# A change to a kernel

A Trainium2 kernel in raw Bass. Each change is traced through the code before it is run; then its result is given, and at the end why.

## The inputs

From the reference program:

~~~python
D_MODEL = 1024
BATCH = 1
SEQ = 256
DEPTH = 1
ROPE_THETA = 500000.0
NORM_EPS = 1e-6
BLOCK_Q = 128
MLA_HEADS = 8
MLA_NOPE_DIM = 64
MLA_ROPE_DIM = 32
MLA_QK_DIM = MLA_NOPE_DIM + MLA_ROPE_DIM
MLA_V_DIM = 64
MLA_Q_RANK = 384
MLA_KV_RANK = 256
MLA_WIDTH = MLA_HEADS * MLA_V_DIM
DIFF_HEADS = 4
DIFF_HEAD_DIM = 64
DIFF_V_DIM = 2 * DIFF_HEAD_DIM
DIFF_ROT_DIM = DIFF_HEAD_DIM // 4
DIFF_QK_WIDTH = DIFF_HEADS * 2 * DIFF_HEAD_DIM
DIFF_WIDTH = DIFF_HEADS * DIFF_V_DIM
N_BRANCHES = 2
IN_SIZES = (MLA_Q_RANK, MLA_KV_RANK, MLA_ROPE_DIM, DIFF_QK_WIDTH, DIFF_QK_WIDTH, DIFF_WIDTH, N_BRANCHES * D_MODEL)
IN_WIDTH = MLA_Q_RANK + MLA_KV_RANK + MLA_ROPE_DIM + 2 * DIFF_QK_WIDTH + DIFF_WIDTH + N_BRANCHES * D_MODEL
FFN_HIDDEN = ((-(-8 * D_MODEL // 3) + 255) // 256) * 256
GRID_W = 64
CTX_LEN = 256
D_MIX = D_MODEL
D_POOL = D_MIX // 2
POOL_WINDOWS = (2, 4, 8, 16)
POOL_GW = D_POOL // len(POOL_WINDOWS)
D_ATTN = D_MIX - D_POOL
NA_HEADS = 8
NA_KH_MAX = 8
def setup_inputs(seed=0):
    out = dict(first_inputs(seed))
    for name, value in second_inputs(seed + 1).items():
        if name != "x":
            out[name + "_2"] = value
    return out
def setup_inputs(seed=0):
    import zlib
    import numpy as np
    out = dict(_drawn_inputs(seed))
    spreads = {}
    factors = {'norm_mix_g': 2.706,
     'b_gate': 2.768,
     'mla_q_norm_g': 8.0,
     'mla_kv_norm_g': 8.0,
     'diff_lambda_k1': 8.0,
     'diff_lambda_q2': 8.0,
     'diff_subln_g': 5.108,
     'norm_ffn_g': 3.403,
     'ada_b_2': 4.395,
     'norm1_g_2': 4.705,
     'pool_scale_2': 2.796,
     'na_rpb_2': 8.0,
     'norm2_g_2': 8.6}
    for name, (base, spread) in spreads.items():
        noise = np.random.default_rng([zlib.crc32(name.encode()), seed]).standard_normal(out[name].shape)
        drawn = base * np.exp(spread * noise) if base else spread * noise
        out[name] = jnp.asarray(drawn.astype(out[name].dtype))
    for name, factor in factors.items():
        out[name] = (out[name] * factor).astype(out[name].dtype)
    return out
~~~

## The kernel

This version passes the check below. Parts that the changes do not touch are left out, as marked.

~~~python
import math
import numpy as np
import concourse.bass as bass
from concourse import mybir
from concourse.alu_op_type import AluOpType as ALU
F32 = mybir.dt.float32
F32R = mybir.dt.float32r
U32 = mybir.dt.uint32
I32 = mybir.dt.int32
BF16 = mybir.dt.bfloat16
ACT = mybir.ActivationFunctionType
AXX = mybir.AxisListType.X
P = 128
# ... lines 14 to 30 left out
PE_H, NKEYS, TOPK = 8, 128, 16
# ... lines 32 to 40 left out
K_IDENT, K_ONES, K_IOTA, K_MASK, K_FREQ = 0, 128, 256, 384, 640
HALF_M, HALF_D = ROPE // 2, DIFF_ROT // 2
N_FREQ = HALF_M + HALF_D
N_CONST = K_FREQ + N_FREQ
RING_SLOTS = 5
BLOCK = 1024
SLOT = 2 * BLOCK
POOL_SHARE = dict(early=-4, early_G=2, ctx_in2=1, w_gate=2, w_up=2, down=2, wq=1)
AHEAD = 3
UNIT = 256
HID_BUFS = 3
ADA_FIRST_BUFS, ADA_BUFS = 3, 4
SELECT_ORDER = "HDHHDHHDHHDHEDEEDEEDEEDEEDEE"
EARLY_BESIDE_G = 21
CTX_UNIT = 8
G_WORDS = NKEYS * T
SBUF_BASE = 16512
OFF = dict(
    gates_T=0, dq=4096, dk=5120, dv=6144, lat=7168, qm=8512, kv=10048, km=12096, lat_hi=13632, lat_lo=14912,
    qm_T=16192, km_T=18240, dq_T=20288, dk_T=21312, o_mla=22336, o_diff=23360,
    xres=24384, xs=26432, score_bufs=26432, prob_T=28480, rope_tmp=29504, rope=30016, small=30304, posi=52288, turns=52296,
    oa_hi=7168, oa_lo=8192, ob_hi=9216, ob_lo=10240, merged=16192, merged_hi=12096, merged_lo=14144,
    c_rows=30688, ada_junk=(51520, 52344), gate_diag=4096, ada_bufs=(47104, 48128, 49152, 0, 1024, 2048, 3072),
# ... lines 64 to 70 stand in the diff
class Events:
    def __init__(self, sem, order=None):
        self.sem, self.count, self.fixed = sem, 0, order is not None
        self.number = {key: n + 1 for n, key in enumerate(order or ())}
    def at(self, *key):
        return self.sem, self.number[key]
    def inc(self, *key):
        self.count += 1
        if self.fixed:
            assert self.number[key] == self.count, (key, self.count)
        else:
            self.number[key] = self.count
        return self.sem, 1
class Waits:
    def __init__(self, eng):
        self.eng, self.passed = eng, {}
    def wait_ge(self, sem, value):
        if value > self.passed.get(id(sem), 0):
            self.eng.wait_ge(sem, value)
            self.passed[id(sem)] = value
# ... lines 91 to 104 left out
TG = 4
N_G = T // TG
# ... lines 107 to 120 left out
    def plain(key, src, kc, n, before=0):
# ... lines 122 to 162 left out
    for at in range(N_UNITS + V_LAG):
# ... lines 164 to 206 left out
def build(nc, a, out, parked_x, parked_g2, parked_units):
    from contextlib import ExitStack
    ctx = ExitStack()
    with ctx:
        sem = lambda name: ctx.enter_context(nc.semaphore(name))
        def place(name, words, dt=F32, offset=None):
            o = OFF[name] if offset is None else offset
            return nc.alloc_sbuf_tensor_at("sb_" + name, [P, words], dt, offset=SBUF_BASE + 4 * o)[:, :]
# ... lines 215 to 260 left out
        banks = [ctx.enter_context(nc.psum_tensor(f"bank{i}", [P, 512], F32)) for i in range(8)]
        bank_full = [sem(f"bank{b}_full") for b in range(8)]
        bank_free = [sem(f"bank{b}_free") for b in range(8)]
        use_of, n_used, idle_banks = {}, [0] * 8, list(range(8))
        def psum(*key):
            return banks[use_of[key][0]]
        def full(*key):
            b, n = use_of[key]
            return bank_full[b], n + 1
        def freed(*key):
            b, n = use_of[key]
            return bank_free[b], n + 1
        def fills(*key):
            return bank_full[use_of[key][0]], 1
        def gives(*key):
            return bank_free[use_of[key][0]], 1
        NORMS = ("x", "ffn", "ctx", "mix", "peer")
        SHIFTED = ("ctx", "mix", "peer")
        pairs_of = lambda names, n=NT: [(s, t) for s in names for t in range(n)]
        units = [("ffn", u) for u in range(N_FFN)] + [("peer", at) for at in range(N_UNITS)]
        att_items = [("causal", i) for i in range(32)] + [("na", i) for i in range(16)]
        squared = Events(sem("squared"))
        rms_done = Events(sem("rms_done"), pairs_of(("x",)) + [("lat", 0), ("lat", 1), ("lat", 2), ("lat", 3), ("od", 0)]
                          + pairs_of(("ffn", "ctx", "mid", "mix", "peer", "end")))
        mean_done = Events(sem("mean_done"))
        scaled = [Events(sem(f"scaled{t}"), pairs_of(NORMS, 2)) for t in range(NT)]
        chunk_lo = Events(sem("chunk_lo"), pairs_of(SHIFTED, 4))
        normed = Events(sem("normed"), pairs_of(("mid", "end")))
        hi_out = Events(sem("hi_out"))
# ... lines 290 to 296 stand in the diff
        rope_done = Events(sem("rope_done"), pairs_of(("kpe", "dq", "dk", "qm")))
        km_nope = Events(sem("km_nope"), [(t,) for t in range(NT)])
        km_pe = Events(sem("km_pe"), [(t,) for t in range(NT)])
        att_max, att_exp, att_inv = (Events(sem(n), att_items) for n in ("att_max", "att_exp", "att_inv"))
        od_mixed = Events(sem("od_mixed"), [(h, qb) for h in range(DIFF_H) for qb in range(NT)])
        od_scaled = Events(sem("od_scaled"), [(t, h) for t in range(NT) for h in range(DIFF_H)])
        gate_open = Events(sem("gate_open"))
        merged_sum, merged_lo = (Events(sem(n), [(j,) for j in range(4)]) for n in ("merged_sum", "merged_lo"))
        ada_done = Events(sem("ada_done"), ADA_STEPS)
        mod_done = Events(sem("mod_done"), [(n,) for n in ("csh1", "csc1", "sh1", "sc1", "sh2", "sc2")])
        hid_gated = Events(sem("hid_gated"), units[N_FFN:])
        hid_hi = Events(sem("hid_hi"))
        hid_lo = Events(sem("hid_lo"), units)
        x5_pool, x5_dve = (Events(sem(n), [(t,) for t in range(NT)]) for n in ("x5_pool", "x5_dve"))
        best_done = Events(sem("best_done"))
        cand_done = Events(sem("cand_done"), [(h,) for h in range(PE_H)])
        places_eq = Events(sem("places_eq"))
        places_done = Events(sem("places_done"), [(h,) for h in range(PE_H - 1)])
        picked = Events(sem("picked"), [(h,) for h in range(PE_H)] + [("weight",)])
        top_exp, top_sub = Events(sem("top_exp")), Events(sem("top_sub"), [()])
        hot_eq, hot_done = Events(sem("hot_eq"), [(q,) for q in range(N_G)]), Events(sem("hot_done"), [(q,) for q in range(N_G)])
        x6_pool = Events(sem("x6_pool"), [(t,) for t in range(NT)])
# ... lines 319 to 326 left out
        act_self, dve_self, pool_self = (Events(sem(f"{n}_self")) for n in ("act", "dve", "pool"))
        const, cols, stat, pick_T = place("const", N_CONST), place("cols", N_COLS), place("stat", 490), place("pick_T", 3 * T)
        xres, posi = place("xres", NT * D), place("posi", NT, I32)
# ... lines 330 to 341 left out
        iota = const[:, K_IOTA:K_IOTA + P]
# ... lines 343 to 360 left out
        rope_w, rope_tmp, turns = place("rope", 6 * nf), place("rope_tmp", 512), place("turns", nf, I32)
# ... lines 362 to 402 left out
        ctx_T = pair("ctx", DC)
        zx, zc = token_buf("zx", 2048), token_buf("zc", 1024)
        band = place("band", 2048)
        bands = band.rearrange("p (k g t) -> p k g t", k=NT, g=4)
        pool_w = place("pool_w", 512)
        q_T, k_T, kc_T = (by_chunk(place(n, 1024)) for n in ("q_T", "k_T", "kc_T"))
        attn = token_buf("attn", 512)
        pooled_T = by_chunk(place("pooled_T", 1024))
        gated = place("gated", 1024)
        pq_T = by_chunk(place("pq_T", 4096))
        keys_T = place("keys_T", 2048)
        TW = 2 * NT
        s_all = place("s", 4096).rearrange("p (h g n) -> p h g n", h=PE_H, g=TW)
        s_work = place("s_work", 512).rearrange("p (g n) -> p g n", g=TW)
        v12 = place("v12", 512).rearrange("p (h t w k) -> p h t w k", h=PE_H, t=NT, w=2)
        i12 = place("i12", 512, U32).rearrange("p (h g k) -> p h g k", h=PE_H, g=TW)
        i12f = place("i12f", 512).rearrange("p (h g k) -> p h g k", h=PE_H, g=TW)
        cand = place("cand", 4096).rearrange("p (h t k) -> p h t k", h=PE_H, t=NT)
        cand_work = place("cand_work", 512).rearrange("p (t k) -> p t k", t=NT)
# ... lines 422 to 429 stand in the diff
        weight = place("weight", 256).rearrange("p (t h k) -> p t h k", t=NT, h=PE_H)
        best, total16, inv16 = (stat_col(NT * PE_H) for _ in range(3))
        iota16 = iota[:, 0:TOPK]
        early_buf = [place(f"early{i}", 512, F32, o) for i, o in enumerate(OFF["early"])]
        Gw = place("G", G_WORDS)
        Gv = by_chunk(Gw)
        pT = pick_T.rearrange("p (w t) -> p w t", w=3)
        hot = [place(f"hot{i}", 1024, F32, OFF["hid"] + 1024 * i).rearrange("p (w t n) -> p w t n", w=2, n=P) for i in range(HOT_BUFS)]
        end_i, end_g2_i, end_g_i = span["end_x",][0], span["end_g2",][0], span["end_g",][0]
        end_tmp = Gw[:, 2048:4096].rearrange("p (t d) -> p t d", t=NT)
        HEADS_1 = (("qm", qm, qm_T, [(h * MLA_QK, MLA_QK) for h in range(MLA_H)]),
                   ("km", km, km_T, [(h * MLA_QK, MLA_QK) for h in range(MLA_H)]),
                   ("dq", dq, dq_T, [(h * P, P) for h in range(DIFF_H)]),
                   ("dk", dk, dk_T, [(h * P, P) for h in range(DIFF_H)]))
        HEADS_2 = {"kc": (zc, 0, kc_T), "q": (zx, 512, q_T), "k": (zx, 1024, k_T)}
        causal = []
        for h in range(MLA_H):
            for qb in range(NT):
                causal.append(dict(q=qm_T[0:MLA_QK, h, qb * P:(qb + 1) * P], k=km_T[0:MLA_QK, h, 0:(qb + 1) * P], n=(qb + 1) * P, scale=MLA_QK ** -0.5,
# ... lines 449 to 463 left out
        def tensor_program(e):
            pe = Waits(e)
            def take(*key):
                b = idle_banks.pop(0)
                use_of[key] = (b, n_used[b])
                n_used[b] += 1
                if n_used[b] > 1:
                    pe.wait_ge(bank_free[b], n_used[b] - 1)
                return banks[b]
            def give(*key):
                idle_banks.append(use_of[key][0])
            def norm_turns(stage):
                for c2 in range(DC // 2):
                    bank = take("norm", stage, c2)
# ... lines 478 to 484 left out
                    ins.then_inc(*fills("norm", stage, c2))
                    give("norm", stage, c2)
            def token_panel(key, x, ready):
                first_i, last_i = span[key][0], span[key][-1]
                n = plan[first_i].n
                opened = [take(key, t) for t in range(NT)]
                k0 = 0
                for i in span[key]:
# ... lines 493 to 500 left out
                    for t in range(NT):
                        for k in range(kb):
                            ins = e.matmul(opened[t][:, 0:n], x.hi[:, k0 + k, t * P:(t + 1) * P], lo[:, k, :], start=False, stop=i == last_i and k == kb - 1)
                        if i == last_i:
                            ins.then_inc(*fills(key, t))
# ... lines 506 to 510 left out
                for t in range(NT):
                    give(key, t)
            def feature_panel(key, x, ready):
                first_i, last_i = span[key][0], span[key][-1]
                bank = take(key)
# ... lines 516 to 534 left out
                ins.then_inc(*fills(key))
                release[last_i] = [full(key)]
                give(key)
            def whole(steps):
                for _ in steps:
                    pass
            def rows_onto(acc, key, unit, first, last):
                i0 = span[key][0]
                hid = hid_pair[unit[1] % HID_BUFS]
                for half_ in range(2):
# ... lines 545 to 554 left out
                    for t in range(NT):
                        for k in range(2):
                            ins = e.matmul(psum(acc, 2 * half_ + t)[:, :], hid.hi[:, k, t * P:(t + 1) * P], lo[:, k, :], start=False, stop=last and k == 1)
                        if last:
                            ins.then_inc(*fills(acc, 2 * half_ + t))
# ... lines 560 to 564 left out
            def head_turns(name, src, dst_blocks, *after):
                for i0 in range(0, len(dst_blocks), 2):
                    bank = take(name, i0)
# ... lines 568 to 572 left out
                    ins.then_inc(*fills(name, i0))
                    give(name, i0)
            norm_turns("x")
            xn = act_chunks("x")
            for j in range(2):
                whole(token_panel(("lat", j), act_T, xn))
            for j in range(3):
                whole(token_panel(("d", j), act_T, xn))
                if j == 1:
                    for c in range(5):
                        bank = take("latT", c)
# ... lines 584 to 586 left out
                        ins.then_inc(*fills("latT", c))
                        give("latT", c)
            lat_in = [freed("latT", c) for c in range(5)]
            for j in range(2):
                whole(token_panel(("uq", j), lat_T.part(0, 3), lat_in[0:3]))
            for j in range(2):
                whole(token_panel(("ukv", j), lat_T.part(3, 2), lat_in[3:5]))
            for j in range(2):
                whole(feature_panel(("gate", j), act_T, xn))
# ... lines 596 to 606 left out
            for what, i in CAUSAL_ORDER:
                it = causal[min(i, N_CAUSAL - 1)]
                kc = it["n"] // P
                if what == "scores":
                    bank = take("causal", "scores", i)
# ... lines 612 to 614 left out
                    e.matmul(bank[:, 0:it["n"]], it["q"], it["k"], start=True, stop=True).then_inc(*fills("causal", "scores", i))
                    give("causal", "scores", i)
                elif what == "turn":
                    bank = take("causal", "turn", i)
# ... lines 619 to 621 left out
                    ins.then_inc(*fills("causal", "turn", i))
                    give("causal", "turn", i)
                elif what == "values":
                    bank = take("causal", "values", i)
# ... lines 626 to 634 left out
                    ins.then_inc(*fills("causal", "values", i))
                    give("causal", "values", i)
# ... lines 637 to 639 left out
            for j in range(4):
                whole(feature_panel(("b_mla", j), oa_T, oa_in))
            head_turns("ob", o_diff, [(c * P, P) for c in range(4)], od_scaled.at(1, DIFF_H - 1))
            ob_in = [freed("ob", 0)] * 2 + [freed("ob", 2)] * 2
            for j in range(4):
                whole(feature_panel(("b_diff", j), ob_T, ob_in))
            for j in range(2):
                whole(token_panel(("w_out", j), merged_T, [merged_lo.at(c // 2) for c in range(DC)]))
            norm_turns("ffn")
            hn = act_chunks("ffn")
            for b in range(4):
                take("ffn_acc", b)
            def gate_row(name):
                for half_ in range(2):
                    bank = take(name, half_)
                    pe.wait_ge(*gate_diag.at(name))
                    e.matmul(bank[:, :], ones, diag[:, half_ * 512:(half_ + 1) * 512], start=True, stop=True).then_inc(*fills(name, half_))
                    give(name, half_)
            for u in range(N_FFN + 1):
                if u < N_FFN:
                    whole(feature_panel(("w_gate", u), act_T, hn))
                    if u == 4:
                        gate_row("g1")
                    whole(feature_panel(("w_up", u), act_T, hn))
# ... lines 664 to 667 left out
            for b in range(4):
                give("ffn_acc", b)
            hc = act_chunks("ctx")
            for j in (2, 3):
                whole(token_panel(("ctx_in2", j), ctx_T, hc))
# ... lines 673 to 676 left out
            for j in (1, 2, 3):
# ... lines 678 to 682 left out
                whole(steps)
                if j == 2:
                    head_turns("q", zx, [(512 + c, n) for c, n in blocks4], freed(("in2", 1), 0), freed(("in2", 1), 1))
            def pooled_group(g):
                bank = take("pool", g)
# ... lines 688 to 692 left out
                ins.then_inc(*fills("pool", g))
                give("pool", g)
                bank2 = take("pool_w", g)
                pe.wait_ge(pool_w_in, 16)
                pe.wait_ge(*freed("pool", g))
                e.matmul(bank2[:, 0:T], pool_w[:, g * P:(g + 1) * P], pooled_T[:, g, :], start=True, stop=True).then_inc(*fills("pool_w", g))
                give("pool_w", g)
# ... lines 700 to 710 left out
            for what, i in NA_ORDER:
                h, qb, lo = i // NT, i % NT, i // NT % 2 * 64
                if what == "scores":
                    q = q_T[lo:lo + 64, h // 2, qb * P:(qb + 1) * P]
                    for part, kk in enumerate((k_T, kc_T)):
                        bank = take("na", "scores", i, part)
# ... lines 717 to 719 left out
                        e.matmul(bank[:, 0:T], q, kk[lo:lo + 64, h // 2, :], start=True, stop=True).then_inc(*fills("na", "scores", i, part))
                    for part in range(2):
                        give("na", "scores", i, part)
                elif what == "turn":
                    bank = take("na", "turn", i)
# ... lines 725 to 727 left out
                    ins.then_inc(*fills("na", "turn", i))
                    give("na", "turn", i)
                elif what == "values":
                    bank = take("na", "values", i)
                    pe.wait_ge(*freed("na", "turn", i))
                    for t in range(NT):
                        pe.wait_ge(*freed(("in2", 3), t))
                        pe.wait_ge(*freed(("ctx_in2", 3), t))
                    o = h // 2 * P
                    vals = [zx[:, k, 1536 + o:1536 + o + P] for k in range(NT)] + [zc[:, k, 512 + o:512 + o + P] for k in range(NT)]
                    for k in range(4):
                        ins = e.matmul(bank[:, 0:P], pt_ring[i % 2][:, k * P:(k + 1) * P], vals[k], start=k == 0, stop=k == 3)
                    ins.then_inc(*fills("na", "values", i))
                    give("na", "values", i)
                elif what == "beside":
                    next(beside, None)
            head_turns("mixa", attn, blocks4, freed("na", "values", N_NA - 1))
            mix_in = [freed("pool_w", g) for g in range(4)] + [freed("mixa", 0)] * 2 + [freed("mixa", 2)] * 2
            for j in range(2):
# ... lines 747 to 752 stand in the diff
                pe.wait_ge(keys_in, 16)
                for t in range(NT):
                    for w in range(2):
                        o, c = (2 * t + w) * P, 2 * h + w
                        ins = e.matmul(bank[:, o:o + P], pq_T[:, c, t * P:(t + 1) * P], keys_T[:, c * P:(c + 1) * P], start=True, stop=True)
                ins.then_inc(*fills("s", h))
                give("s", h)
            n_h = n_e = 0
            for what in SELECT_ORDER:
                if what == "H":
                    panel = feature_panel(("wq", n_h), act_T, h2)
                    next(panel)
                    if n_h > 1:
                        key_scores(n_h - 1)
                    whole(panel)
                    if n_h == 0:
                        key_scores(0)
                    n_h += 1
                elif what == "E":
# ... lines 772 to 775 left out
                    whole(panel)
                    n_e += 1
            early_panel = None
            for what, n, b in expert_matrix_order():
                if what == "u":
                    if b == 0:
                        early_panel = feature_panel(("uT", n), act_T, h2)
                    next(early_panel, None)
                elif what == "picks":
                    for t in range(NT):
                        bank = take("picks", t)
                        pe.wait_ge(*picked.at(PE_H - 1))
                        pe.wait_ge(*picked.at("weight"))
                        for w, src in enumerate((pick[:, 2 * t], pick[:, 2 * t + 1], weight[:, t])):
                            ins = e.transpose(bank[:, w * P:(w + 1) * P], src.rearrange("p h k -> p (h k)"), ident)
                        ins.then_inc(*fills("picks", t))
                        give("picks", t)
                else:
                    bank, h = take("G", n), hot[n % HOT_BUFS]
                    pe.wait_ge(*hot_done.at(n))
                    for j in range(TG):
# ... lines 797 to 802 stand in the diff
                if at < N_UNITS and UNIT_ORDER[at] >= EARLY:
                    whole(feature_panel(("uT", UNIT_ORDER[at]), act_T, h2))
                if at >= V_LAG:
                    v = at - V_LAG
                    rows_onto("peer_acc", ("v", v), ("peer", v), v == 0, v == N_UNITS - 1)
        hid_used = {}
        def scalar_program(e):
            act = Waits(e)
            done_hi = [0]
            let_go = set()
            def hi_until(key, n=None):
                end = min(span[key][-1 if n is None else n] + AHEAD, len(plan) - 1)
                while done_hi[0] <= end:
                    i = done_hi[0]
                    if i >= R and not plan[i - R].split and i - R not in let_go:
                        break
                    done_hi[0] += 1
                    if plan[i].split:
                        act.wait_ge(*in_slot(i))
                        e.activation(flat_of(i, "hi"), flat_of(i, "raw"), ACT.Copy).then_inc(hi_done[i % R], 1)
# ... lines 823 to 836 left out
            def norm_out(stage, gain, shift=None, gain_ready=()):
                for c2 in range(DC // 2):
# ... lines 839 to 847 left out
                    else:
# ... lines 849 to 854 left out
                        ins.then_inc(*gives("norm", stage, c2))
            def copy_out(dst, src, *key):
                act.wait_ge(*full(*key))
                e.activation(dst, src, ACT.Copy).then_inc(*gives(*key))
# ... lines 859 to 921 left out
            for what, i in CAUSAL_ORDER:
# ... lines 923 to 931 left out
                elif what == "values":
# ... lines 933 to 942 left out
                    e.activation(dst, psum("causal", "values", i)[:, it["part"]], ACT.Copy, scale=inv_of[i % 4]).then_inc(*gives("causal", "values", i))
# ... lines 944 to 963 left out
            for u in range(N_FFN + 1):
                if u < N_FFN:
# ... lines 966 to 970 left out
                    e.activation(hid_raw[i], by_chunk(psum(("w_gate", u))[:, :]), ACT.Silu).then_inc(*gives(("w_gate", u)))
# ... lines 972 to 1023 left out
            for what, i in NA_ORDER:
                h, qb, lo = i // NT, i % NT, i // NT % 2 * 64
                buf = sb_ring[i % 4]
                if what == "scores":
# ... lines 1028 to 1030 left out
                    e.activation(buf[:, T:2 * T], psum("na", "scores", i, 1)[:, 0:T], ACT.Copy, scale=NA_SCALE).then_inc(*gives("na", "scores", i, 1))
# ... lines 1032 to 1040 left out
                elif what == "values":
                    act.wait_ge(*att_inv.at("na", i))
                    act.wait_ge(*full("na", "values", i))
                    e.activation(attn[:, qb, h * 64:(h + 1) * 64], psum("na", "values", i)[:, lo:lo + 64], ACT.Copy, scale=inv_of[i % 4]).then_inc(*gives("na", "values", i))
# ... lines 1045 to 1053 left out
            def early_out(u):
# ... lines 1055 to 1057 left out
                e.activation(by_chunk(early_buf[b]), by_chunk(psum(("uT", u))[:, :]), ACT.Gelu).then_inc(*gives(("uT", u)))
# ... lines 1059 to 1061 left out
            for what in SELECT_ORDER:
                if what == "H":
                    hi_until(("wq", n_h))
                    copy_out(pq_T[:, 2 * n_h:2 * n_h + 2, :], by_chunk(psum(("wq", n_h))[:, :]), ("wq", n_h))
                    copy_out(s_all[:, n_h], psum("s", n_h)[:, :].rearrange("p (g n) -> p g n", g=TW), "s", n_h)
# ... lines 1067 to 1071 left out
                else:
                    if n_d == PE_H:
                        act.wait_ge(*top_sub.at())
                        e.activation(topv, topv, ACT.Exp).then_inc(*top_exp.inc())
                    n_d += 1
            order = list(expert_matrix_order())
            for at in range(len(order) + G_LATER):
                if at < len(order) and order[at][0] == "u":
                    hi_until(("uT", order[at][1]), order[at][2])
                elif at < len(order) and order[at][0] == "G":
                    q = order[at][1]
                    act.wait_ge(*hot_eq.at(q))
                    for j in range(TG):
                        h = hot[q % HOT_BUFS][:, 1, j, :]
                        ins = e.activation(h, h, ACT.Copy, scale=pT[:, 2, q * TG + j:q * TG + j + 1])
                    ins.then_inc(*hot_done.inc(q))
                if at >= G_LATER:
                    what, n, b = order[at - G_LATER]
                    if what == "G":
# ... lines 1091 to 1096 left out
                        copy_out(Gv[:, :, n * TG:(n + 1) * TG], psum("G", n)[:, :].rearrange("p (t i) -> p i t", t=TG), "G", n)
                    elif b == 1:
                        early_out(n)
            for at in range(N_UNITS + V_LAG):
                if at < N_UNITS:
                    i, u = at % HID_BUFS, UNIT_ORDER[at]
                    if u >= EARLY:
# ... lines 1104 to 1107 left out
                        e.activation(hid_raw[i], by_chunk(psum(("uT", u))[:, :]), ACT.Gelu).then_inc(*gives(("uT", u)))
# ... lines 1109 to 1121 left out
        x6_dve = Events(sem("x6_dve"), [(t,) for t in range(NT)])
        def vector_program(e):
# ... lines 1124 to 1136 left out
            def own(ins):
                ins.then_inc(*dve_self.inc())
                dve.wait_ge(*dve_self.at())
# ... lines 1140 to 1149 left out
            def mod_columns(name):
# ... lines 1151 to 1153 left out
                if "sc" in name:
                    own(ins)
                    ins = e.scalar_tensor_tensor(mcol[name], mcol[name], 1.0, col("norm2_g" if name == "sc2" else "norm1_g", 0, DC), ALU.add, ALU.mult)
                if name in ("g1", "g2"):
                    own(ins)
# ... lines 1159 to 1168 left out
            def squares(stage, t, src, junk):
                own(e.tensor_tensor_reduce(junk, src, src, 1.0, 0.0, ALU.mult, ALU.add, rms[stage, t][0]))
# ... lines 1171 to 1182 left out
            def norm_lo(stage, gain=None, dst=None):
                dst = act_T if dst is None else dst
                for c2 in range(DC // 2):
                    if gain is not None:
# ... lines 1187 to 1190 left out
                        ins.then_inc(*gives("norm", stage, c2))
                    else:
# ... lines 1193 to 1195 left out
                        own(e.tensor_copy(to.hi, v))
                        e.tensor_tensor(to.lo, v, to.hi.bitcast(F32), ALU.subtract).then_inc(*chunk_lo.inc(stage, c2))
            def copy_out(dst, src, *key):
                dve.wait_ge(*full(*key))
                e.tensor_copy(dst, src).then_inc(*gives(*key))
# ... lines 1201 to 1204 left out
            def pair_lo(name, i0, dst):
                dve.wait_ge(*hi_out.at(name, i0))
                e.tensor_tensor(dst.lo, by_chunk(psum(name, i0)[:, :]), dst.hi.bitcast(F32), ALU.subtract).then_inc(*gives(name, i0))
# ... lines 1208 to 1220 left out
            own(e.tensor_copy(posf, posi))
            dve.wait_ge(const_in, 16)
            for t in range(NT):
                own(e.tensor_scalar(ang[:, t * N_FREQ:(t + 1) * N_FREQ], freq, posf[:, t:t + 1], None, ALU.mult))
# ... lines 1225 to 1228 left out
            own(e.tensor_scalar(turns, ang, 1.0 / two_pi, None, ALU.mult))
            own(e.tensor_copy(nturn, turns))
            own(e.scalar_tensor_tensor(red, nturn, -c1, ang, ALU.mult, ALU.add))
            for c in (c2, c3):
                own(e.scalar_tensor_tensor(red, nturn, -c, red, ALU.mult, ALU.add))
            def wrapped(v):
                own(e.tensor_scalar(tmp, v, math.pi, -two_pi, ALU.is_gt, ALU.mult))
                own(e.tensor_tensor(v, v, tmp, ALU.add))
                own(e.tensor_scalar(tmp, v, -math.pi, two_pi, ALU.is_lt, ALU.mult))
                own(e.tensor_tensor(v, v, tmp, ALU.add))
# ... lines 1239 to 1241 left out
            own(e.tensor_scalar(ang, red, math.pi / 2, None, ALU.add))
            wrapped(ang).then_inc(*angle.inc("cos"))
            dve.wait_ge(lam_in, 16)
            for i in range(2):
                ins = e.tensor_tensor_reduce(lam_junk, lam_rows[:, 2 * i * DIFF_D:(2 * i + 1) * DIFF_D], lam_rows[:, (2 * i + 1) * DIFF_D:(2 * i + 2) * DIFF_D],
                                             1.0, 0.0, ALU.mult, ALU.add, lam_s[:, i:i + 1])
                if i == 0:
                    own(ins)
            ins.then_inc(*lam_step.inc("dots"))
            dve.wait_ge(*lam_exp.at())
            own(e.tensor_scalar(lam_neg, lam_e[:, 1:2], -LAMBDA_INIT, None, ALU.add))
            e.tensor_tensor(lam_neg, lam_neg, lam_e[:, 0:1], ALU.subtract).then_inc(*lam_step.inc("minus"))
            take_ada("lat", 1)
            for j, dst in enumerate((dq, dk, dv)):
# ... lines 1256 to 1269 left out
                if j == 1:
                    for c in range(5):
                        dve.wait_ge(*hi_out.at("latT", c))
                        g = cols[:, COLS["q_norm_g"][0] + c:COLS["q_norm_g"][0] + c + 1]
                        e.scalar_tensor_tensor(lat_T.lo[:, c, :], psum("latT", c)[:, 0:T], g, lat_T.hi[:, c, :].bitcast(F32), ALU.mult, ALU.subtract).then_inc(*gives("latT", c))
# ... lines 1275 to 1314 left out
            for what, i in CAUSAL_ORDER:
                it = causal[min(i, N_CAUSAL - 1)]
                buf = sb_ring[i % 4][:, 0:it["n"]]
                if what == "scores":
                    dve.wait_ge(*(full("causal", "turn", i - 4) if i >= 4 else full("norm", "x", DC // 2 - 1)))
                    dve.wait_ge(*full("causal", "scores", i))
                    e.scalar_tensor_tensor(buf, psum("causal", "scores", i)[:, 0:it["n"]], it["scale"], mask[:, 2 * P - it["n"]:2 * P], ALU.mult, ALU.add).then_inc(*gives("causal", "scores", i))
# ... lines 1322 to 1338 left out
            for t in range(NT):
                for h in range(DIFF_H):
                    v = o_diff[:, t, h * P:(h + 1) * P]
                    dve.wait_ge(*od_mixed.at(h, t))
                    own(e.tensor_tensor_reduce(rope_tmp[:, 256:384], v, v, 1.0, 0.0, ALU.mult, ALU.add, tot[:, t * DIFF_H + h:t * DIFF_H + h + 1]))
            mean_of("od", 0, DIFF_V)
            dve.wait_ge(*rms_done.at("od", 0))
            own(e.tensor_scalar(r, r, 1.0 - LAMBDA_INIT, None, ALU.mult))
# ... lines 1347 to 1351 left out
            for j in range(4):
# ... lines 1353 to 1355 left out
                e.tensor_tensor(merged[:, 2 * j:2 * j + 2, :], by_chunk(psum(("b_mla", j))[:, :]), gates_T[:, 2 * j:2 * j + 2, :], ALU.mult).then_inc(*gives(("b_mla", j)))
# ... lines 1357 to 1359 left out
            for j in range(4):
# ... lines 1361 to 1364 left out
                e.tensor_tensor(gb, by_chunk(psum(("b_diff", j))[:, :]), gb, ALU.mult).then_inc(*gives(("b_diff", j)))
# ... lines 1366 to 1371 left out
            for j in range(2):
                lo_until(("w_out", j))
                for t in range(NT):
                    v = xr[:, t, 512 * j:512 * (j + 1)]
                    dve.wait_ge(*full(("w_out", j), t))
                    e.tensor_tensor(v, psum(("w_out", j), t)[:, :], v, ALU.add).then_inc(*gives(("w_out", j), t))
# ... lines 1378 to 1399 left out
            for u in range(N_FFN + 1):
                if u < N_FFN:
# ... lines 1402 to 1411 left out
                    e.tensor_tensor(hid_raw[i], by_chunk(psum(("w_up", u))[:, :]), hid_raw[i], ALU.mult).then_inc(*gives(("w_up", u)))
# ... lines 1413 to 1423 left out
            for half_ in range(2):
                for t in range(NT):
                    v = xr[:, t, half_ * 512:(half_ + 1) * 512]
                    dve.wait_ge(*full("ffn_acc", 2 * half_ + t))
                    e.tensor_tensor(v, psum("ffn_acc", 2 * half_ + t)[:, :], v, ALU.add).then_inc(*gives("ffn_acc", 2 * half_ + t))
# ... lines 1429 to 1438 left out
                    e.scalar_tensor_tensor(xv[:, t, :], xv[:, t, :], rms[stage, t][2], cut_of(gain_i, "full")[:, 0, :], ALU.mult, ALU.mult).then_inc(*normed.inc(stage, t))
# ... lines 1440 to 1465 left out
            def beside_na():
# ... lines 1467 to 1475 left out
                for g in range(4):
# ... lines 1477 to 1479 left out
                    e.scalar_tensor_tensor(act_T.lo[:, g, :], psum("pool_w", g)[:, 0:T], col("pool_scale", g), act_T.hi[:, g, :].bitcast(F32), ALU.mult, ALU.subtract).then_inc(*gives("pool_w", g))
# ... lines 1481 to 1485 left out
            for what, i in NA_ORDER:
                h, qb = i // NT, i % NT
                buf = sb_ring[i % 4]
                if what == "scores":
# ... lines 1490 to 1495 left out
                    e.scalar_tensor_tensor(buf[:, 0:T], psum("na", "scores", i, 0)[:, 0:T], NA_SCALE, cut_of(blk, "full")[:, 0, o:o + T], ALU.mult, ALU.add).then_inc(*gives("na", "scores", i, 0))
# ... lines 1497 to 1513 left out
            for j in range(2):
                lo_until(("w_out2", j))
                c = slice(512 * j, 512 * (j + 1))
                for t in range(NT):
# ... lines 1518 to 1522 left out
                    dve.wait_ge(*full(("w_out2", j), t))
                    e.tensor_tensor(g, psum(("w_out2", j), t)[:, :], g1row[:, c], ALU.mult).then_inc(*gives(("w_out2", j), t))
                    if j == 1:
                        dve.wait_ge(*freed(("w_out2", 1), t))
                        e.tensor_tensor(xr[:, t, c], g, xr[:, t, c], ALU.add).then_inc(*x5_dve.inc(t))
            norm_both("peer", xr, [x5_pool.at(1), x5_dve.at(1)], [full("na", "turn", N_NA - 1)])
            norm_lo("peer")
            def top16(rows):
                for x, _, vals, _ in rows:
                    ins = e.max(vals[:, 0:8], x)
                own(ins)
                for x, work, vals, _ in rows:
                    ins = e.match_replace(work, vals[:, 0:8], x, LOWEST)
                ins.then_inc(*dve_self.inc())
                for x, _, vals, idx in rows:
                    e.max_index(idx[:, 0:8], vals[:, 0:8], x)
                dve.wait_ge(*dve_self.at())
                for _, work, vals, _ in rows:
                    ins = e.max(vals[:, 8:16], work)
                own(ins)
# ... lines 1543 to 1553 stand in the diff
                own(top16([(cand[:, h, t, :], cand_work[:, t, :], topv[:, NT * h + t, :], topi[:, NT * h + t, :]) for t in range(NT)]))
                ti = topi[:, NT * h:NT * (h + 1), :]
                each = lambda c, n: c.unsqueeze(1).to_broadcast([P, n, TOPK])
                e.tensor_tensor(ab[:, h, :, 0, :], ti, each(four, NT), ALU.logical_shift_right)
                own(e.tensor_tensor(ab[:, h, :, 1, :], ti, each(fifteen, NT), ALU.bitwise_and))
                own(e.tensor_tensor(abf[:, h], ab[:, h].rearrange("p t w k -> p (t w) k"), each(nought, TW), ALU.add))
# ... lines 1560 to 1566 stand in the diff
            def sum_places(h):
                if h < PE_H - 1:
                    dve.wait_ge(*places_done.at(h))
                e.tensor_reduce(pick[:, :, h, :], eq[:, h % 2], AXX, ALU.add).then_inc(*picked.inc(h))
            dve.wait_ge(*x5_pool.at(1))
            n_h = n_d = n_e = 0
            for what in SELECT_ORDER:
                if what == "H":
                    lo_until(("wq", n_h))
                    n_h += 1
                elif what == "E":
                    lo_until(("uT", n_e))
                    n_e += 1
                else:
                    h = n_d
                    if h < PE_H:
                        best_keys(h)
                    if h >= 2:
                        sum_places(h - 2)
                    if h >= 1:
                        best_pairs(h - 1)
                        if h == PE_H:
                            own(e.tensor_copy(best, topv[:, :, 0]))
                            e.tensor_tensor(topv, topv, best.unsqueeze(2).to_broadcast([P, NT * PE_H, TOPK]), ALU.subtract).then_inc(*top_sub.inc())
                        match_places(h - 1)
                    n_d += 1
            sum_places(PE_H - 1)
            dve.wait_ge(*top_exp.at())
            own(e.tensor_reduce(total16, topv, AXX, ALU.add))
            own(e.reciprocal(inv16, total16))
            e.tensor_tensor(weight.rearrange("p t h k -> p h t k"), topv.rearrange("p (h t) k -> p h t k", t=NT),
                            inv16.rearrange("p (h t) -> p h t", t=NT).unsqueeze(3).to_broadcast([P, PE_H, NT, TOPK]), ALU.mult).then_inc(*picked.inc("weight"))
            for what, n, b in expert_matrix_order():
                if what == "u":
                    lo_until(("uT", n), b, 1)
                elif what == "picks":
                    for t in range(NT):
                        copy_out(pT[:, :, t * P:(t + 1) * P], psum("picks", t)[:, 0:3 * P].rearrange("p (w t) -> p w t", w=3), "picks", t)
                    for t in range(NT):
                        dve.wait_ge(*freed("picks", t))
                else:
                    h = hot[n % HOT_BUFS]
# ... lines 1609 to 1616 stand in the diff
                    i, u = at % HID_BUFS, UNIT_ORDER[at]
                    if u >= EARLY:
                        lo_until(("uT", u))
                        dve.wait_ge(*freed(("uT", u)))
                    else:
                        n_loaded[i] += 1
                        dve.wait_ge(hid_in[i], 16 * n_loaded[i])
                    dve.wait_ge(*freed("G", N_G - 1))
                    e.tensor_tensor(hid_raw[i], hid_raw[i], Gv[:, 2 * u:2 * u + 2, :], ALU.mult).then_inc(*hid_gated.inc("peer", at))
                    hid_left(("peer", at), i)
                if at >= V_LAG:
                    lo_until(("v", at - V_LAG))
            x6, g2 = cut_of(end_i, "full"), cut_of(end_g2_i, "full")
            dve.wait_ge(*in_slot(end_g2_i))
            dve.wait_ge(*in_slot(end_i))
            for half_ in range(2):
                c = slice(half_ * 512, (half_ + 1) * 512)
                for t in range(NT):
                    n = 2 * half_ + t
                    g = Gw[:, n * 512:(n + 1) * 512]
                    dve.wait_ge(*full("peer_acc", n))
                    e.tensor_tensor(g, psum("peer_acc", n)[:, :], g2[:, 0, c], ALU.mult).then_inc(*gives("peer_acc", n))
# ... lines 1639 to 1644 left out
        def pool_program(e):
# ... lines 1646 to 1658 left out
            def inverse_rms(stage, t):
# ... lines 1660 to 1662 left out
                e.tensor_tensor(r, mean, half if n == 1 else half.to_broadcast([P, n]), ALU.pow).then_inc(*rms_done.inc(stage, t))
            def rope(name, v, c0, heads, stride, half_n, f0, *ready):
                for w in ready:
                    pool.wait_ge(*w)
                pool.wait_ge(*trig.at("cos"))
                for t in range(NT):
                    w = v[:, t, 0:heads * stride].rearrange("p (h s) -> p h s", s=stride)
                    x1, x2 = w[:, :, c0:c0 + half_n], w[:, :, c0 + half_n:c0 + 2 * half_n]
                    co = cos_t[:, t * N_FREQ + f0:t * N_FREQ + f0 + half_n].unsqueeze(1).to_broadcast([P, heads, half_n])
                    si = sin_t[:, t * N_FREQ + f0:t * N_FREQ + f0 + half_n].unsqueeze(1).to_broadcast([P, heads, half_n])
                    n = heads * half_n
                    tm = [rope_tmp[:, i * 128:i * 128 + n].rearrange("p (h s) -> p h s", s=half_n) for i in range(4)]
                    pool.wait_ge(rope_done.sem, rope_done.count)
                    e.tensor_tensor(tm[0], x1, co, ALU.mult)
                    e.tensor_tensor(tm[1], x2, si, ALU.mult)
                    e.tensor_tensor(tm[2], x2, co, ALU.mult)
                    e.tensor_tensor(tm[3], x1, si, ALU.mult).then_inc(*pool_self.inc())
                    pool.wait_ge(*pool_self.at())
                    e.tensor_tensor(x1, tm[0], tm[1], ALU.subtract)
                    e.tensor_tensor(x2, tm[2], tm[3], ALU.add).then_inc(*rope_done.inc(name, t))
            e.dma_start(posi, a["pos"]).then_inc(pos_in, 16)
            e.dma_start(lam_rows, a["lam"].partition_broadcast(P)).then_inc(lam_in, 16)
            e.dma_start(subln, a["subln"].partition_broadcast(P)).then_inc(subln_in, 16)
# ... lines 1686 to 1694 stand in the diff
            for j in range(2):
                lo_until(("lat", j))
            for j in range(2):
                for t in range(NT):
                    pool.wait_ge(*freed(("lat", j), t))
            rope("kpe", kpe, 0, 1, ROPE, HALF_M, 0)
            for j in range(3):
                lo_until(("d", j))
                if j == 0:
                    for t in range(2 * NT):
                        inverse_rms("lat", t)
            for name, v, j in (("dq", dq, 0), ("dk", dk, 1)):
                rope(name, v, 0, 8, DIFF_D, HALF_D, HALF_M, *[freed(("d", j), t) for t in range(NT)])
            for j in range(2):
                lo_until(("uq", j))
            rope("qm", qm, NOPE, MLA_H, MLA_QK, HALF_M, 0, *[freed(("uq", j), t) for j in range(2) for t in range(NT)])
            for j in range(2):
                lo_until(("ukv", j))
            pool.wait_ge(*rope_done.at("kpe", 1))
            for t in range(NT):
# ... lines 1715 to 1717 left out
                e.tensor_copy(km_h[:, :, NOPE:MLA_QK], kpe[:, t, :].unsqueeze(1).to_broadcast([P, MLA_H, ROPE])).then_inc(*km_pe.inc(t))
# ... lines 1719 to 1770 left out
            def pairs_and_places(h):
                if h < PE_H:
                    pool.wait_ge(*best_done.at(h))
                    e.tensor_tensor(cand[:, h].rearrange("p t (a b) -> p t a b", a=TOPK),
                                    v12[:, h, :, 0, :].unsqueeze(3).to_broadcast([P, NT, TOPK, TOPK]),
                                    v12[:, h, :, 1, :].unsqueeze(2).to_broadcast([P, NT, TOPK, TOPK]), ALU.add).then_inc(*cand_done.inc(h))
                if 1 <= h < PE_H:
                    v = eq[:, (h - 1) % 2]
                    pool.wait_ge(*places_eq.at(h - 1))
                    e.tensor_tensor(v, v, i12f[:, h - 1].unsqueeze(2).to_broadcast([P, TW, TOPK, TOPK]), ALU.mult).then_inc(*places_done.inc(h - 1))
# ... lines 1781 to 1940 left out
~~~

## The check

Each version is built for the chip and then run in the instruction-level simulator with its race detector on. The run must end, and the outputs must be finite and agree with the reference within bounds. A version can fail by a data race, a semaphore race, a deadlock, NaN or inf, wrong values, a read of memory that it has not written, or a refusal by the build. The simulator fills memory that was never written with NaN and refuses most reads of bytes that still belong to an earlier tile.

## Change 1, to the kernel above

~~~diff
--- before.py
+++ after.py
@@ -64,7 +64,7 @@
     ctx_hi=8192, ctx_lo=10240, zx=12288, zc=16384, q_T=18432, k_T=19456, kc_T=20480, attn=21504, pooled_T=22528,
     mix_hi=0, mix_lo=2048, g1row=5120, g2row=30720, gated=18432, band=6144, pool_w=23552, shifted=28480,
     s=0, cand=4096, pq_T=8192, eq=12288, s_work=14336, cand_work=14848, v12=18432, i12=18944, i12f=19456, abf=19968, keys_T=20480,
-    topv=15360, topi=15616, ints=52864, ab=15872, pick=16384, weight=16896,
+    topv=15360, topi=15616, ab=15872, pick=16384, weight=16896,
     early=(22528, 23040, 23552, 52288),
     G=0, act_hi=32768, act_lo=34816, ring=36864, hid=36864 + 5 * 2048, const=50176, cols=50840, mod=50968, stat=51024, pick_T=51520,
 )
@@ -290,7 +290,6 @@
         trig = Events(sem("trig"))
         angle = Events(sem("angle"), [("sin",), ("cos",)])
         lam_step = Events(sem("lam_step"), [("dots",), ("minus",)])
-        ints_set = Events(sem("ints_set"), [()])
         lam_exp, silu_c = Events(sem("lam_exp")), Events(sem("silu_c"))
         gate_diag = Events(sem("gate_diag"), [("g1",), ("g2",)])
         lat_scaled = Events(sem("lat_scaled"), [(t, j) for t in range(NT) for j in range(2)])
@@ -422,8 +421,6 @@
         eq = place("eq", 2048).rearrange("p (b g k a) -> p b g k a", b=2, g=TW, a=TOPK)
         topv = place("topv", 256).rearrange("p (g k) -> p g k", k=TOPK)
         topi = place("topi", 256, U32).rearrange("p (g k) -> p g k", k=TOPK)
-        ints = place("ints", 8, U32)
-        four, fifteen, nought = (ints[:, i:i + 1] for i in range(3))
         ab = place("ab", 512, U32).rearrange("p (h t w k) -> p h t w k", h=PE_H, t=NT, w=2)
         abf = place("abf", 512).rearrange("p (h g k) -> p h g k", h=PE_H, g=TW)
         pick = place("pick", 512).rearrange("p (g h k) -> p g h k", g=TW, h=PE_H)
@@ -747,6 +744,7 @@
                 whole(token_panel(("w_out2", j), act_T, mix_in))
             norm_turns("peer")
             h2 = act_chunks("peer")
+            take("numbers")
             def key_scores(h):
                 bank = take("s", h)
                 pe.wait_ge(*freed(("wq", h)))
@@ -797,6 +795,7 @@
                         ins = e.matmul(bank[:, j * P:(j + 1) * P], h[:, 1, j, :], h[:, 0, j, :], start=True, stop=True)
                     ins.then_inc(*fills("G", n))
                     give("G", n)
+            give("numbers")
             for b in range(4):
                 take("peer_acc", b)
             for at in range(N_UNITS + V_LAG):
@@ -1543,11 +1542,19 @@
                 for _, work, vals, idx in rows:
                     ins = e.max_index(idx[:, 8:16], vals[:, 8:16], work)
                 return ins
+            b, n = use_of["numbers",]
+            numbers = banks[b][:, :]
+            iota_p, whole = numbers[:, 0:P], numbers[:, P:P + 3].bitcast(I32)
+            four, fifteen, nought = (whole[:, i:i + 1] for i in range(3))
+            dve.wait_ge(bank_free[b], n)
+            e.tensor_copy(iota_p, iota)
+            for c, value in ((four, 4), (fifteen, 15), (nought, 0)):
+                ins = e.memset(c, value)
+            own(ins)
             def best_keys(h):
                 dve.wait_ge(*freed("s", h))
                 top16([(s_all[:, h, g, :], s_work[:, g, :], v12[:, h, g // 2, g % 2, :], i12[:, h, g, :]) for g in range(TW)]).then_inc(*best_done.inc(h))
                 dve.wait_ge(*best_done.at(h))
-                dve.wait_ge(*ints_set.at())
                 e.tensor_tensor(i12f[:, h], i12[:, h], nought.unsqueeze(1).to_broadcast([P, TW, TOPK]), ALU.add)
             def best_pairs(h):
                 dve.wait_ge(*cand_done.at(h))
@@ -1560,7 +1567,7 @@
             def match_places(h):
                 v = eq[:, h % 2]
                 e.tensor_tensor(v, abf[:, h].unsqueeze(3).to_broadcast([P, TW, TOPK, TOPK]),
-                                iota16.unsqueeze(1).unsqueeze(1).to_broadcast([P, TW, TOPK, TOPK]), ALU.is_equal).then_inc(*places_eq.inc(h))
+                                iota_p[:, 0:TOPK].unsqueeze(1).unsqueeze(1).to_broadcast([P, TW, TOPK, TOPK]), ALU.is_equal).then_inc(*places_eq.inc(h))
                 if h == PE_H - 1:
                     dve.wait_ge(*places_eq.at(h))
                     own(e.tensor_tensor(v, v, i12f[:, h].unsqueeze(2).to_broadcast([P, TW, TOPK, TOPK]), ALU.mult))
@@ -1609,8 +1616,9 @@
                     if n >= HOT_BUFS:
                         dve.wait_ge(*full("G", n - HOT_BUFS))
                     toks = slice(n * TG, (n + 1) * TG)
-                    e.tensor_tensor(h, iota.unsqueeze(1).unsqueeze(1).to_broadcast([P, 2, TG, P]),
+                    e.tensor_tensor(h, iota_p.unsqueeze(1).unsqueeze(1).to_broadcast([P, 2, TG, P]),
                                     pT[:, 0:2, toks].unsqueeze(3).to_broadcast([P, 2, TG, P]), ALU.is_equal).then_inc(*hot_eq.inc(n))
+            e.tensor_copy(best[:, 0:1], iota_p[:, 0:1]).then_inc(*gives("numbers"))
             n_loaded = [0] * HID_BUFS
             for at in range(N_UNITS + V_LAG):
                 if at < N_UNITS:
@@ -1686,9 +1694,6 @@
             for i, name in enumerate(("c", "c_ctx")):
                 e.dma_start(c_rows[:, i * D:(i + 1) * D], a[name].partition_broadcast(P)).then_inc(c_in, 16)
             e.memset(half, -0.5).then_inc(*pool_self.inc())
-            for col_, value in ((four, 4), (fifteen, 15), (nought, 0)):
-                ins = e.memset(col_, value)
-            ins.then_inc(*ints_set.inc())
             pool.wait_ge(*pool_self.at())
             for t in range(NT):
                 inverse_rms("x", t)
~~~

### Trace

1. Hunks, in order.
 - OFF: `ints=52864` is removed; the SBUF map loses 8 words.
 - Semaphores: `ints_set` is removed.
 - Tiles: `ints`, `four`, `fifteen` and `nought` in SBUF are removed.
 - PE, after `norm_turns("peer")`: `take("numbers")` takes one of 8 PSUM banks, with no matmul.
 - PE, after the G loop: `give("numbers")` returns it before `take("peer_acc", b)`.
 - DVE, before `best_keys`: `use_of["numbers",]`, views of the bank, a wait on `bank_free[b]`, one copy of iota, three memsets, then `own`. The `ints_set` wait goes.
 - DVE `match_places`: iota now comes from PSUM.
 - DVE hot compare: iota now comes from PSUM. After the loop a copy into `best[:, 0:1]` increments `gives("numbers")`.
 - Pool: the three memsets and the `ints_set` increment go.

2. Removed block: does any other wait go with it? The only printed wait on `ints_set` was in `best_keys`, and it is removed too. In the Pool program `e.memset(half, -0.5).then_inc(*pool_self.inc())` stays, followed by `pool.wait_ge(*pool_self.at())`, so the guard on `half` is intact.

3. Names. `take(*key)` stores under the tuple `("numbers",)`, and `use_of["numbers",]` uses the same tuple. The bookkeeping is filled while the tensor program is built, which every `full` call in the other programs already needs. `whole` in the vector program is a local name of that function. `b`, `n` and `c` are rebound, but the printed inner functions take their own.

4. Is the bank empty when DVE writes it? `use_of` holds (b, n), where n is the number of earlier uses. The PE executes `pe.wait_ge(bank_free[b], n_used[b] - 1)`, which is n, and DVE executes `dve.wait_ge(bank_free[b], n)`. Each earlier use gave one increment, so all earlier readers are done and the earlier matmuls with them. The write is ordered.

5. Operand rules. Iota is F32, 128 words, and the three integers are I32, so every PSUM write is 4 bytes wide as the Trainium skill's PSUM page requires. The views cover words 0..130 of a 512-word bank. At most one tensor input may come from PSUM:
 - `abf` (SBUF) with `iota_p`: one.
 - `pT` (SBUF) with `iota_p`: one.
 - `ti` with `four` or `fifteen`, and `i12` with `nought`: one.
 The integers are now I32 beside U32 `topi` and `ab`. The bit patterns 4, 15 and 0 are the same in both types. The Trainium skill does not say that a mixed signedness is refused, so this remains a small open risk at the build.

6. Written before read? The memsets come before the `own` wait, DVE is strict FIFO, and the increment sits on the last memset. `best_keys(0)` first reads `nought` after that wait, and `match_places(0)` reads `iota_p` later still. Every byte read is written under that view. No other engine touches the bank while it is held, since `take` cannot pop it, so no bank collision arises from the hold itself.

7. Does seven-bank rotation jam the G loop? `hid` spans 47104 to 50176, three buffers of 1024 words. PE matmul n waits `hot_done.at(n)`, and DVE waits `full("G", n - HOT_BUFS)`. ACT copies G n out after `G_LATER` more items, whose value is left out. No cycle shows in the printed lines; this stays open on that one constant.

8. The last copy, `e.tensor_copy(best[:, 0:1], iota_p[:, 0:1]).then_inc(*gives("numbers"))`, adds 1 to `bank_free[b]`, making it n+1. `best` was last read by the DVE subtraction before `top_sub`, so overwriting it harms nothing. The next taker waits for n+1, and that is met.

9. What of the other counter, `bank_full[b]`? `full(*key)` returns `bank_full[b], n + 1`, with n from `n_used`, which `take("numbers")` raised by one. Only `fills(...)` raises `bank_full`. For this use nothing calls `fills("numbers")`: between the take and the give no added line has a matmul, and no added DVE line increments `bank_full`. With n earlier uses, `bank_full[b]` is n after the hold while the bookkeeping counts n+1 uses. The next use is stored as (b, n+1); its fill brings the semaphore to n+1, but `full` asks for n+2. That is one short.

10. Is the bank used again? `give` appends at the back and `take` pops the front. After the G loop the other seven banks have been given back and "numbers" comes last: r0..r6, b. `for b in range(4): take("peer_acc", b)` takes r0..r3, leaving r4, r5, r6, b. Then each `feature_panel(("uT", UNIT_ORDER[at]), ...)` with unit >= EARLY takes one bank and returns it. First trip r4, second r5, third r6, fourth the numbers bank.

11. Are there four such panels? SELECT_ORDER holds 11 letters E and `EARLY_BESIDE_G = 21`, which suggests 32 early units. 128*128 experts over UNIT 256 would be 64 units, leaving 32 late panels. The definitions of EARLY and UNIT_ORDER are left out, but a branch for late units exists in all five programs, and four are far fewer than 32.

12. Following that fourth late panel with n=20 as an example. PE waits `bank_free[b]` >= 21, which is met by step 8. It runs the matmuls, and `fills` takes `bank_full[b]` from 20 to 21. ACT must know the bank is full before `e.activation(hid_raw[i], by_chunk(psum(("uT", u))...), ACT.Gelu).then_inc(*gives(("uT", u)))`; its wait line is left out, yet the helper `full` gives 22. The feature panel also records `release[last_i] = [full(key)]`, printed, with the same 22, for refilling ring slots.

13. Could a later fill supply the missing one? The next use of b is four late panels on, and `take` makes the PE wait `bank_free[b]` >= 22. That increment is the Gelu's, which waits for `bank_full[b]` >= 22. DVE in turn holds at `dve.wait_ge(*freed(("uT", u)))`. PE waits for ACT and ACT waits for a PE fill behind that wait, so the cycle closes. The ring release at 22 also stops the weight loads. No timing avoids it.

14. Weighing. The SBUF removals, the single PSUM input, the 4-byte writes and the write order all close. The signed/unsigned mix and `G_LATER` are small unseen risks. The certain fault is the missing `bank_full` increment for the "numbers" use, met in the final expert loop at the fourth late unit, where every later `full` on that bank asks for one more than is ever posted. The forecast is a deadlock.

Verdict before the run: it deadlocks (chance of passing: 4 in 100).

### Result

The version was refused by the build.

~~~text
AssertionError: tensor_tensor: the bit-vector op logical_shift_right needs in0, in1 and out of the same dtype (or, for a shift of a 64-bit in0, a uint32 in1), got in0 dt.uint32, in1 dt.int32 and out dt.uint32 (neuron-cc: its ISA check s3s3d3_tt_src_dst_dtype fails with "inst failed assertion check")
  line 1943, in kernel: build(nc, aps, out, parked_x, parked_g2, parked_units)
  line 1880, in build: block.vector(vector_program)
  line 1594, in vector_program: best_pairs(h - 1)
  line 1564, in best_pairs: e.tensor_tensor(ab[:, h, :, 0, :], ti, each(four, NT), ALU.logical_shift_right)
~~~

## Trying a fix

The message refuses `logical_shift_right` in `best_pairs`: in0 `ti` and out `ab` are uint32, in1 is int32. That in1 is `four`, cut from `whole`, which change 1 views with `bitcast(I32)`; the removed `ints` tile was U32. Step 5 left this mix open. `fifteen` would meet `bitwise_and` with the same mix. A U32 view supplies the dtype to all three constants at once. Steps 9 to 13 name a second fault, which the build stop hid: `take("numbers")` raises `n_used`, yet nothing raises `bank_full[b]`, so the next `full` on that bank asks for one increment too many. The DVE copy that fills the bank can post `fills("numbers")`; it runs after `bank_free[b]` reaches n and before `gives("numbers")`.

~~~diff
--- before.py
+++ after.py
@@ -1545,8 +1545,8 @@
             b, n = use_of["numbers",]
             numbers = banks[b][:, :]
-            iota_p, whole = numbers[:, 0:P], numbers[:, P:P + 3].bitcast(I32)
+            iota_p, whole = numbers[:, 0:P], numbers[:, P:P + 3].bitcast(U32)
             four, fifteen, nought = (whole[:, i:i + 1] for i in range(3))
             dve.wait_ge(bank_free[b], n)
-            e.tensor_copy(iota_p, iota)
+            e.tensor_copy(iota_p, iota).then_inc(*fills("numbers"))
             for c, value in ((four, 4), (fifteen, 15), (nought, 0)):
                 ins = e.memset(c, value)
~~~

All three integer operands become uint32, so the shift and the mask have one dtype, and the memsets stay 4 bytes wide. `bank_full[b]` goes from n to n+1 after every earlier fill was counted, and the next PE fill follows `gives("numbers")`, so n+2 is reached in order. New is a DVE increment on a semaphore that only PE raised in the printed lines. Seven-bank rotation with the unseen `G_LATER` remains a small risk. Chance of passing: 86 in 100.

The patched version passed the check.

The run confirms that the patched version, which was not run on a chip, builds and passes. `bitcast(U32)` cures the refusal for the check. The line with `fills("numbers")` adds the count that the hold lacked, but no run tested it alone, so the deadlock behind it is argued from the code and not proven. No new wait is added and no part of the change is given up; the numbers stay in PSUM.

## Why change 1 failed

The rule comes from the message: a bit-vector `tensor_tensor` needs in0, in1 and out of one declared dtype, and its exception for 64-bit shifts does not apply here. The builder asserts it while the vector program is emitted, before any instruction runs. In the earlier kernel `place("ints", 8, U32)` gave the constants the dtype of `topi` and `ab`, and so protected both bit operations.

On a chip. The build refuses this version, so no program exists and nothing reaches a chip.

The trace in hindsight. Step 5 went wrong. It saw "I32 beside U32 `topi` and `ab`", reasoned that the bit patterns are the same, and left "a small open risk". Equal patterns do not make equal operand dtypes. The diff itself showed the change of type, and both bit operations read the new views. That mismatch deserved a finding, and a refusal by the build comes before any deadlock in the simulator, so step 14 ranked the two wrongly.

Steps 9 to 13 stand on recount: with n = 20 the late panel's fill brings `bank_full[b]` to 21, while `full` asks for 22. The build stopped first, so this deadlock was not run. It also rests on lines that are left out: the definitions of `EARLY` and `UNIT_ORDER`, and ACT's wait before the late Gelu.

To carry over. When an operand of a shift or bitwise `tensor_tensor` is moved to a new buffer or bitcast, compare the declared dtypes of in0, in1 and out one by one, since equal bit patterns do not satisfy the check. Rank a build refusal ahead of any fault that needs the program to run.
